# A change to a kernel

A Trainium2 kernel in Tile. Each change is traced through the code before it is run; then its result is given, and at the end why.

## The inputs

From the reference program:

~~~python
D_MODEL = 2048
BATCH = 1
SEQ = 256
DEPTH = 1
CHUNK = 64
MEM_LEN = 256
D_MIX = D_MODEL
D_POOL = D_MIX // 2
POOL_WINDOWS = (2, 4, 8, 16)
N_POOL_GROUPS = len(POOL_WINDOWS)
POOL_GROUP = D_POOL // N_POOL_GROUPS
D_GLA = D_MIX - D_POOL
GLA_HEADS = 4
GLA_DV = D_GLA // GLA_HEADS
GLA_DK = GLA_DV // 2
D_GLA_K = GLA_HEADS * GLA_DK
GLA_GATE_RANK = 16
GLA_GATE_TEMP = 16.0
XATTN_HEADS = 4
XATTN_HEAD_DIM = D_MODEL // XATTN_HEADS
D_FF = ((8 * D_MODEL // 3 + 255) // 256) * 256
RMS_EPS = 1e-6
IN_SPLITS = (D_POOL,
             D_POOL + D_GLA_K,
             D_POOL + 2 * D_GLA_K,
             D_POOL + 2 * D_GLA_K + D_GLA,
             D_POOL + 2 * D_GLA_K + 2 * D_GLA)
IN_COLS = D_POOL + 2 * D_GLA_K + 2 * D_GLA + GLA_GATE_RANK
kernel_name = "hymba_pool_gla_macaron_memxattn"
_drawn_inputs = setup_inputs
def setup_inputs(seed: int = 0) -> dict:
    key = jax.random.key(seed)
    ks = jax.random.split(key, 32)
    def dense(k, shape, fan_in):
        return jax.random.normal(k, shape, jnp.float32) * (fan_in ** -0.5)
    def gain(k, shape):
        return 1.0 + 0.02 * jax.random.normal(k, shape, jnp.float32)
    L = DEPTH
    return {
        "x": jax.random.normal(ks[0], (BATCH, SEQ, D_MODEL), jnp.float32),
        "mem": jax.random.normal(ks[1], (BATCH, MEM_LEN, D_MODEL), jnp.float32),
        "ffn1_norm": gain(ks[2], (L, D_MODEL)),
        "ffn1_w_gate": dense(ks[3], (L, D_MODEL, D_FF), D_MODEL),
        "ffn1_w_up": dense(ks[4], (L, D_MODEL, D_FF), D_MODEL),
        "ffn1_w_down": dense(ks[5], (L, D_FF, D_MODEL), D_FF),
        "mix_norm": gain(ks[6], (L, D_MODEL)),
        "w_in": dense(ks[7], (L, D_MODEL, IN_COLS), D_MODEL),
        "pool_w": dense(ks[8], (L, N_POOL_GROUPS, POOL_GROUP, POOL_GROUP), POOL_GROUP),
        "pool_scale": 1.0 + 0.1 * jax.random.normal(ks[9], (L, D_POOL), jnp.float32),
        "gla_w_a2": dense(ks[10], (L, GLA_GATE_RANK, D_GLA_K), GLA_GATE_RANK),
        "gla_b_a": 0.1 * jax.random.normal(ks[11], (L, D_GLA_K), jnp.float32),
        "gla_head_norm": gain(ks[12], (L, D_GLA)),
        "w_out": dense(ks[13], (L, D_MIX, D_MODEL), D_MIX),
        "xattn_norm": gain(ks[14], (L, D_MODEL)),
        "mem_norm": gain(ks[15], (L, D_MODEL)),
        "xattn_w_q": dense(ks[16], (L, D_MODEL, D_MODEL), D_MODEL),
        "xattn_w_kv": dense(ks[17], (L, D_MODEL, 2 * D_MODEL), D_MODEL),
        "xattn_w_o": dense(ks[18], (L, D_MODEL, D_MODEL), D_MODEL),
        "ffn2_norm": gain(ks[19], (L, D_MODEL)),
        "ffn2_w_gate": dense(ks[20], (L, D_MODEL, D_FF), D_MODEL),
        "ffn2_w_up": dense(ks[21], (L, D_MODEL, D_FF), D_MODEL),
        "ffn2_w_down": dense(ks[22], (L, D_FF, D_MODEL), D_FF),
        "final_norm": gain(ks[23], (D_MODEL,)),
    }
def setup_inputs(seed=0):
    import zlib
    import numpy as np
    out = dict(_drawn_inputs(seed))
    spreads = {}
    factors = {'ffn1_norm': 5.649,
     'mix_norm': 3.272,
     'gla_b_a': 3.692,
     'gla_head_norm': 8.0,
     'xattn_norm': 8.0,
     'mem_norm': 8.0,
     'ffn2_norm': 21.445,
     'final_norm': 8.263}
    for name, (base, spread) in spreads.items():
        noise = np.random.default_rng([zlib.crc32(name.encode()), seed]).standard_normal(out[name].shape)
        drawn = base * np.exp(spread * noise) if base else spread * noise
        out[name] = __import__('jax').numpy.asarray(drawn.astype(out[name].dtype))
    for name, factor in factors.items():
        out[name] = (out[name] * factor).astype(out[name].dtype)
    return out
~~~

## The kernel

This version passes the check below. Parts that the changes do not touch are left out, as marked.

~~~python
from contextlib import ExitStack
import concourse.bass as bass
import concourse.tile as tile
from concourse import mybir
from concourse.masks import make_identity
F32 = mybir.dt.float32
F32R = mybir.dt.float32r
AF = mybir.ActivationFunctionType
ALU = mybir.AluOpType
AX = mybir.AxisListType
PSUM = bass.MemoryType.PSUM
P = 128
D = 2048
S = 256
M = 256
FF = 5632
KT = D // P
NB = 512
# ... lines 19 to 21 left out
DV = 256
# ... lines 23 to 27 left out
class Stream:
    AHEAD = 2
    RAW = 3
    FIRST = 4
    def __init__(self):
        self.items = []
        self.units = []
        self.pending = []
        self.behind = set()
# ... lines 37 to 40 left out
    def op(self, f, after=0):
        self.pending.append((after, f))
        self._flush()
    def unit(self, load, f, split=None):
        self.items.append((len(self.units), f))
        self.units.append((load, split))
# ... lines 47 to 50 left out
    def emit(self, load, split):
        done, w, late = -1, {}, []
        for at, (u, f) in enumerate(self.items):
# ... lines 54 to 56 left out
            ahead = min(u, 1) if u < self.FIRST else self.AHEAD
            if u in self.behind:
                ahead = 1
            until = min(u + ahead, len(self.units) - 1)
            while done < until:
                done += 1
                shared = done == until and self.clump_behind(at)
                while late:
                    late.pop(0)()
                w[done], rest = split(done, self.units[done][1], shared)
                def finish(done=done, rest=rest):
                    if rest:
                        rest()
                    if done + self.RAW < len(self.units):
# ... lines 71 to 75 left out
            f(*w.pop(u))
def build(ctx, tc, I, out):
    nc = tc.nc
    st = Stream()
    head = ctx.enter_context(tc.tile_pool(name="head", bufs=1))
    main = ctx.enter_context(tc.tile_pool(name="main", bufs=1))
    wpool = ctx.enter_context(tc.tile_pool(name="wpool", bufs=1))
    const = ctx.enter_context(tc.tile_pool(name="const", bufs=1))
    tmp = ctx.enter_context(tc.tile_pool(name="tmp", bufs=1))
    psum = ctx.enter_context(tc.tile_pool(name="psum", bufs=4, space=PSUM))
    scope = {"stack": None}
    def open_scope(name, shared=None):
        def f():
            scope["shared"] = shared or {}
            scope["stack"] = ExitStack()
            scope["pool"] = scope["stack"].enter_context(
                tc.tile_pool(name=name, bufs=1, reuse_waits="tile")
            )
        return f
    def shared_tile(tag, n, dt, name, bufs):
        homes = scope["shared"].get(tag)
        if homes:
            homes.append(homes.pop(0))
            tag, size, bufs = homes[-1]
        else:
            size = n
        return scope["pool"].tile([P, size], dt, tag=tag, name=name, bufs=bufs)[:, :n]
    def close_scope():
        scope["stack"].close()
        scope["stack"] = None
    def ptile(name):
        return psum.tile([P, 2, NB], F32, tag="ps", name=name)
    def four(ps):
        return ps.rearrange("p a (b c) -> p (a b) c", c=S)
    cnt = [0]
    def uid(s):
        cnt[0] += 1
        return f"{s}{cnt[0]}"
    def ctile():
        return scope["pool"].tile([P, 2, S], F32, tag="c", name=uid("c"), bufs=2)
    def ttile():
        return shared_tile("t", 2 * S, F32, uid("t"), 3).rearrange("p (a b) -> p a b", a=2)
    LINE = 32
    def whole_lines(pool, shape, dt, tag, name, bufs=1):
# ... lines 120 to 122 left out
        t = pool.tile([shape[0], -(-n // LINE) * LINE], dt, tag=tag, name=name, bufs=bufs)[:, :n]
# ... lines 124 to 141 left out
    sums = ctl("sums", [P, 2])
    chain = ctl("chain", [P, 2, 8])
    dram = ctx.enter_context(tc.tile_pool(name="dram", bufs=1, space=bass.MemoryType.DRAM))
    X = [dram.tile([S, 2 * NB], F32, tag=f"X{b}", name=f"X{b}") for b in range(2)]
    xs = main.tile([P, KT, 2, S], F32R, tag="xs", name="xs")
    ys = main.tile([P, KT, 2, S], F32R, tag="ys", name="ys")
# ... lines 148 to 157 left out
    def rsqrt(dst, sums, n, w):
        v, r = chain[:, 0, :w], chain[:, 1, :w]
        nc.vector.tensor_scalar(
            out=v, in0=sums, scalar1=0.25 / n, scalar2=0.25 * EPS, op0=ALU.mult, op1=ALU.add
# ... lines 162 to 172 left out
    def diagonal(col):
        d = scope["pool"].tile([P, P], F32, tag="diag", name=uid("diag"), bufs=2)
# ... lines 175 to 189 left out
                dst[:, kt + j, 0, :], v[:, j, :], AF.Copy, scale=gcol(gain + kt + j)
            )
        for j in range(4):
            lo = low_scaled(dst, kt + j, v[:, j, :], gcol(gain + kt + j))
        return hi, lo
    latest = {}
    def in_turn(engine, f):
        if engine in latest:
            with tc.issue_after(latest[engine].ins):
                latest[engine] = f()
        else:
            latest[engine] = f()
    def behind_weights(f):
        with tc.issue_after(latest["vector"].ins), tc.issue_after(latest["scalar"].ins):
            return f()
    def among_weights(f):
        scalar, vector = behind_weights(f)
# ... lines 207 to 212 stand in the diff
            out=lo, in0=src, in1=f32(hi), op=ALU.subtract
        ))
    def split(hi, lo, src):
        high = nc.scalar.copy(hi, src)
        return high, nc.vector.tensor_tensor(out=lo, in0=src, in1=f32(hi), op=ALU.subtract)
    def split_pair(dst, kt, src):
        split(dst[:, kt : kt + 2, 0, :], dst[:, kt : kt + 2, 1, :], src)
    def row_squares(src, c):
        for h in range(2):
            j = tmp.tile([P, S], mybir.dt.bfloat16, tag="q", name=uid("q"))
            nc.scalar.activation(j, src[h], AF.Square, accum_out=ss[:, h, c : c + 1])
    diag, rows = {}, {}
    def finish_norm(n, spread_too=True):
        nc.vector.tensor_reduce(out=sums, in_=ss[:, :, :n], axis=AX.X, op=ALU.add)
        done = rsqrt(Rcol, sums, D, 2)
        if spread_too:
            diag["R"] = [diagonal(Rcol[:, t : t + 1]) for t in range(2)]
        return done
    def spread_norm():
# ... lines 232 to 234 left out
        R = rows["R"] = scope["pool"].tile([P, S], F32, tag="R", name=uid("R"))
        nc.vector.tensor_copy(R, ps[:, 0, :S])
    def joined(ps, dst, scale=None, first=False):
        c = ctile()
        nc.scalar.copy(c, ps[:, :, S:])
        add = nc.vector.tensor_tensor(out=dst, in0=ps[:, :, :S], in1=c, op=ALU.add)
        if first:
            latest["vector"] = add
        if scale is not None:
            nc.vector.tensor_tensor(out=dst, in0=dst, in1=bc(scale), op=ALU.mult)
    def block_a(srcs, act, evict, delays=(0, 1)):
        n_k = 4 * len(srcs)
        held = {}
        def unit(gi):
            def fn(wh, wl):
                if gi == 0:
                    held["ps"] = [ptile(uid("pa")) for _ in range(2)]
                wh, wl = (w.rearrange("p (k n) -> p k n", n=NB) for w in (wh, wl))
                for kk in range(4):
                    k = 4 * gi + kk
                    last = k == n_k - 1
                    a = act[:, k]
                    for n in range(4):
                        ps = held["ps"][n // 2][:, n % 2, :]
                        cols = slice(n * P, (n + 1) * P)
                        parts = [(ps, wh[:, kk, cols], a.rearrange("p a b -> p (a b)")),
                                 (ps[:, S:], wl[:, kk, cols], a[:, 0, :])]
                        if last:
                            parts.reverse()
                        for i, (o, w, x) in enumerate(parts):
                            nc.tensor.matmul(
                                o, w, x, start=k == 0 and i == 0, stop=last and i == 1
# ... lines 267 to 272 left out
    def products(ps, act, k, h, wh, wl, first, last):
        tok = slice(h * P, (h + 1) * P)
        parts = [(act[:, k, 0, tok], wh), (act[:, k, 0, tok], wl), (act[:, k, 1, tok], wh)]
        for i, (a, w) in enumerate(parts):
            latest["product"] = nc.tensor.matmul(
                ps, a, w, start=first and i == 0, stop=last and i == 2
            )
    def block_t(srcs, act, evict, delays=(0, 0), amid=None):
        n_k = 2 * len(srcs)
        held = {}
        def unit(gi):
            def fn(wh, wl):
                if gi == 0:
                    held["ps"] = [ptile(uid("pt")) for _ in range(2)]
                wh, wl = (w.rearrange("p (k j n) -> p k j n", j=2, n=NB) for w in (wh, wl))
                quarters = [(j, kk) for j in range(2) for kk in range(2)]
                if amid is not None and gi == 0:
                    quarters.sort(key=lambda q: q[1])
                for n, (j, kk) in enumerate(quarters):
                    if amid is not None and n == (1 if gi else 3):
                        amid(gi)
                    k = 2 * gi + kk
                    for h in range(2):
                        products(held["ps"][j][:, h, :], act, k, h, wh[:, kk, j], wl[:, kk, j],
                                 k == 0, k == n_k - 1)
            return fn
        for gi, src in enumerate(srcs):
# ... lines 300 to 305 stand in the diff
        def __init__(self, name, act, pairs, over, room, where=None):
            self.name, self.act, self.pairs, self.over = name, act, pairs, over
            self.room, self.where, self.own = room, where or {}, where is None
        def make(self, g):
            act, i = self.act, self.pairs.index(g)
            n = 3 if self.over else 4
            if self.own and (i == 0 or i >= self.room):
                room, tag = (self.room, self.name) if i == 0 else (1, f"{self.name}{i}")
                t = scope["pool"].tile([P, room * 6 * P], F32R, tag=tag, name=uid(tag))
                held = min(len(self.pairs), self.room) if i == 0 else 1
                t = t[:, : held * 2 * n * P].rearrange("p (g a n s) -> p g a n s", a=2, n=n, s=P)
                self.where.update({i + k: t[:, k] for k in range(held)})
            own = self.where[i]
            a, k = jtile(), slice(2 * g, 2 * g + 2)
            nc.vector.tensor_tensor(
                out=a.rearrange("p (k s) -> p k s", k=2), in0=f32(act[:, k, 0, :]),
                in1=f32(act[:, k, 1, :]), op=ALU.add,
            )
            a = a.rearrange("p (n s) -> p n s", n=4)
            p11, p21, p12, p22 = (a[:, m] for m in range(4))
            nc.vector.tensor_tensor(out=p11, in0=p11, in1=p21, op=ALU.subtract)
            nc.vector.tensor_tensor(out=p21, in0=p22, in1=p21, op=ALU.subtract)
            nc.vector.scalar_tensor_tensor(
                out=p22, in0=p11, scalar=-1.0, in1=p22, op0=ALU.mult, op1=ALU.subtract
            )
            added = nc.vector.tensor_tensor(out=p12, in0=p12, in1=p22, op=ALU.add)
            split(own[:, 0], own[:, 1], a[:, 4 - n :])
            if self.over:
                split(act[:, 2 * g, 0, P:], act[:, 2 * g, 1, P:], p11)
            return None, added
        def parts(self, g):
            i, n = self.pairs.index(g), 3 if self.over else 4
            t = [[self.where[i][:, p, m] for p in range(2)] for m in range(n)]
            return [[self.act[:, 2 * g, p, P:] for p in range(2)]] + t if self.over else t
    SHARE = 768
    def low_parts(lo, src, hi, shared):
        n = lo.shape[1] - (SHARE if shared else 0)
        in_turn("vector", lambda: nc.vector.tensor_tensor(
            out=lo[:, :n], in0=src[:, :n], in1=f32(hi[:, :n]), op=ALU.subtract
        ))
        if shared:
            rest = nc.gpsimd.tensor_tensor(
                out=lo[:, n:], in0=src[:, n:], in1=f32(hi[:, n:]), op=ALU.subtract
            )
            tc.add_manual_dep(
                rest.ins, latest["vector"].ins.name,
                mybir.DependencyInfo(mybir.DependencyClass.Sync, mybir.DependencyReason.DATA),
                reason="between VectorE's sums",
            )
# ... lines 355 to 375 stand in the diff
        low_parts(tl, t, th, shared)
        return [[x.rearrange("p (b n) -> p b n", n=NB) for x in (th, tl, rh, rl)]], None
    def seven(banks, act, sums, g, fresh, ends, weights, order):
        th, tl, rh, rl = weights
        k0, k1, lo, hi = 2 * g, 2 * g + 1, slice(0, P), slice(P, S)
        a11, a12, a22 = ([act[:, k, p, t] for p in range(2)] for k, t in ((k0, lo), (k1, lo), (k1, hi)))
        s3, n1, n4, s2 = sums.parts(g)
        table = {
            "P1": (a11, rh[:, 0], rl[:, 0]), "P3": (n4, rh[:, 1], rl[:, 1]),
            "P2": (a12, rh[:, 2], rl[:, 2]), "P5": (n1, th[:, 0], tl[:, 0]),
            "P7": (s3, th[:, 1], tl[:, 1]), "P6": (s2, th[:, 2], tl[:, 2]),
            "P4": (a22, th[:, 3], tl[:, 3]),
        }
        for n in order:
            (a, b), wh, wl = table[n]
            for j, (x, w) in enumerate(((a, wh), (a, wl), (b, wh))):
                nc.tensor.matmul(
                    banks[n], x, w, start=n in fresh and j == 0, stop=n in ends and j == 2
                )
    def parts_tile():
        return scope["pool"].tile([P, 4, NB], F32, tag="sg", name=uid("sg"), bufs=2)
    def block_s(srcs, act, sums, order, evict, merge=None, sevens=None, late=0, home=parts_tile,
                more=False, amid=None, behind=None):
        sevens = [g for g in order if g in (sevens or sums.pairs)]
        held, seen = {"banks": {}}, set()
# ... lines 401 to 412 left out
        def unit_s(g):
            def fn(weights):
                if g == sevens[0]:
# ... lines 416 to 418 left out
                seen.update(fresh)
                ends = ("P1", "P5", "P6", "P7") if g == sevens[-1] else ()
# ... lines 421 to 426 left out
                seven(held["banks"], act, sums, g, fresh, ends, weights, order)
            return fn
        def unit_p(g):
            def fn(wh, wl):
                open_whole()
                wh, wl = (w.rearrange("p (k j n) -> p k j n", j=2, n=NB) for w in (wh, wl))
                def half(j):
                    for h in range(2):
                        n = names[j, h]
                        for kk in range(2):
                            products(held["banks"][n], act, 2 * g + kk, h, wh[:, kk, j],
                                     wl[:, kk, j], n not in seen and kk == 0,
                                     g == order[-1] and kk == 1 and (not more or j == h == 1))
                        seen.add(n)
                before = behind and behind.get(order.index(g))
                with ExitStack() as stack:
                    for j in (1, 0):
                        if before and j == before[0]:
                            stack.enter_context(tc.issue_after(before[1]().ins))
                        half(j)
            return fn
        def combine():
            e = held["e"] = home()
# ... lines 450 to 455 left out
            last = nc.vector.tensor_tensor(out=e[:, 3], in0=b[:, 1], in1=e[:, 1], op=ALU.add)
            if merge is not None:
                merge(e[:, 2:4], e[:, 0:2])
            return None, last
        def join(j):
# ... lines 461 to 464 left out
            among_weights(lambda: (None, nc.vector.tensor_tensor(
# ... lines 466 to 468 left out
        for at, g in enumerate(order):
            if g in sevens:
                st.unit(srcs[g], unit_s(g), split_seven)
                if g == sevens[-1]:
                    st.op(combine if merge else clump(lambda: among_weights(combine)), late)
            else:
                st.unit(srcs[g], unit_p(g))
            if at in (amid or {}):
                amid[at]()
# ... lines 478 to 480 left out
    def block_b(srcs, act, evict, delay=0):
        n_k = 4 * len(srcs)
        held = {}
        def unit(gi):
            def fn(wh, wl):
                if gi == 0:
                    held["ps"] = ptile(uid("pb"))
                wh, wl = (w.rearrange("p (k n) -> p k n", n=NB) for w in (wh, wl))
                for kk in range(4):
                    k = 4 * gi + kk
                    for h in range(2):
                        products(held["ps"][:, h, :], act, k, h, wh[:, kk], wl[:, kk],
# ... lines 493 to 501 left out
    def wblock(w, n0, k0=0, nk=KT):
        def src(k):
            return lambda raw: wload(raw.rearrange("p (k n) -> p k n", n=NB), w, k, 4, n0)
        return [src(k0 + k) for k in range(0, nk, 4)]
    loaded = []
    def wwide(w, n0, k0=0, nk=KT):
        def src(k):
            def load(raw):
                raw = raw.rearrange("p (k n) -> p k n", n=2 * NB)
                if len(loaded) < 3:
                    for kk in range(2):
                        parts = (0, NB) if not loaded else (0,)
                        for c in parts:
                            n = 2 * NB // len(parts)
                            wload(raw[:, kk : kk + 1, c : c + n], w, k + kk, 1, n0 + c, n)
                else:
                    wload(raw, w, k, 2, n0, 2 * NB)
                next(first_loads, None)
                loaded.append(1)
            return load
        return [src(k0 + k) for k in range(0, nk, 2)]
    def wtwo(wa, wb, n0, k0=0, nk=KT):
        def src(k):
            def load(raw):
                raw = raw.rearrange("p (k j n) -> p k j n", j=2, n=NB)
                for j, w in enumerate((wa, wb)):
                    wload(raw[:, :, j, :], w, k, 2, n0)
            return load
        return [src(k0 + k) for k in range(0, nk, 2)]
    def gain_columns(names, queue):
        t = rows["gain"] = scope["pool"].tile([P, P], F32, tag="gain", name=uid("gain"), bufs=2)
        if len(names) > 1:
            nc.gpsimd.memset(t, 0.0)
        for name, at, n in names:
            queue.dma_start(t[at : at + n, :], I[name].rearrange("o (k p) -> (o k) p", p=P))
    def turn_gains(lo, hi):
# ... lines 538 to 541 left out
        if lo == 0:
            latest["vector"] = copied
    xrows = {}
    def x_tile(b):
        xrows[b] = scope["pool"].tile([P, 2, 2 * NB], F32, tag="sg", name=uid("x"), bufs=2)
# ... lines 547 to 551 left out
        at = (c % 4) * S
# ... lines 553 to 564 left out
    def x_chunk(c):
# ... lines 566 to 572 left out
        for j in range(2):
            rows["parts", c, j] = split_scaled(xs, k + j, v[:, j, :], gcol(G_FFN1 + k + j))
        if c:
            latest["scalar"], latest["vector"] = rows["parts", c, 1]
# ... lines 577 to 580 left out
    def x_squares(c):
        with tc.issue_after(rows["parts", c, 1][0].ins):
# ... lines 583 to 599 left out
    def residual(scale, b, last=1):
        def evict(j, ps):
# ... lines 602 to 605 left out
            if j == last:
# ... lines 607 to 624 left out
    def fold(c, gain):
# ... lines 626 to 632 left out
        def parts():
            return split_four(xs, 4 * c, v, gain)
        among_weights(parts) if c >= 2 else parts()
        for h in range(2):
            q = tmp.tile([P, NB], F32, tag="j", name=uid("j"))
            nc.scalar.activation(q, x[:, h], AF.Square, accum_out=ss[:, h, c : c + 1])
    class IntoX:
        def __init__(self, pairs, after, orders, sevens, over=True, room=2, folds=(1, 1, 1, 1)):
            self.sums, self.folds = Sums("ye", ys, pairs, over, room), folds
            self.after, self.orders, self.sevens = after, orders, sevens
        def make_sums(self, after=None):
            for g, n in zip(self.sums.pairs, after or self.after):
                st.op(lambda g=g: among_weights(lambda: self.sums.make(g)), n)
    WHOLE = IntoX((0, 4), (2, 5), ((1, 2, 3, 5, 0, 6, 4, 7), (1, 2, 0, 3, 4, 5, 6, 7)),
                  ((0, 4), (0, 4)))
    MIXED = IntoX((0, 4), (1, 4), ((1, 2, 3, 6, 0, 5, 4, 7), (1, 2, 3, 0, 4, 5, 6, 7)),
                  ((0, 4), (0, 4)), room=2, folds=(1, 1, 2, 2))
    OUTPUT = IntoX((0, 4, 6), (0, 4, 9), ((1, 2, 3, 5, 0, 6, 4, 7), (1, 2, 0, 3, 4, 5, 6, 7)),
                   ((0, 4), (0, 4, 6)), room=3, folds=(1, 1, 2, 2))
# ... lines 652 to 658 stand in the diff
            if way.sevens[b]:
                block_s(cols, act, way.sums, way.orders[b], residual(scale, b, 0),
# ... lines 661 to 671 stand in the diff
    PAIRS, ORDER = (0, 2, 4, 6), (0, 1, 2, 3, 4, 6, 5, 7)
    CLEAR = 7
    def ffn(wg, wu, wd, down, amid=None, end=None):
        gate = {}
        x_sums = Sums("xe", xs, PAIRS, True, 4)
        def hidden():
            e = scope["pool"].tile([P, 4, NB], F32, tag="sg", name=uid("sg"), bufs=2)
            return {0: e[:, 2:4], 1: e[:, 0:2]}
        def ev_gate(j, c, fresh):
            if fresh and fresh == 1 + j:
                gate["new"] = hidden()
            g = gate["new"][j] if fresh else c
            gate[j] = g
            for h in range(2):
                nc.scalar.activation(g[:, h, :], c[:, h, :], AF.Silu, scale=Rcol[:, h : h + 1])
        def late_up(held, j, c):
            behind_weights(lambda: ev_up(j, c, held))
        def ev_up(j, c, held=gate):
# ... lines 690 to 695 left out
        def turn(g, k, queued=False):
            v = rows_turned(g)
            parts = lambda: split(ys[:, k : k + 4, 0, :], ys[:, k : k + 4, 1, :], v)
            among_weights(parts) if queued else parts()
        for i, g in enumerate(PAIRS):
            st.op(lambda g=g: among_weights(lambda: x_sums.make(g)), (2, 4, 6, 8)[i])
        for lo, n in FF_PARTS:
            whole = n == KT // 4
            for b in range(0, n - 1, 2):
                n0 = (lo + b) * NB
                if lo == b == 0:
                    block_t(wwide(wg, n0), xs, lambda j, ps: ev_gate(j, ps, 1), amid=amid)
                else:
                    block_s(wwide(wg, n0), xs, x_sums, ORDER, lambda j, c: ev_gate(j, c, 0))
                held, up = {}, {}
                into_down = whole and b
                if into_down:
                    st.behind.add(len(st.units) - 1)
                block_s(wwide(wu, n0), xs, x_sums, ORDER, up.__setitem__, late=1)
                st.op(lambda held=held: held.update(gate))
# ... lines 716 to 724 left out
            if n % 2:
# ... lines 726 to 731 left out
                block_s(wtwo(wu, wg, (lo + n - 1) * NB), xs, x_sums, ORDER, both)
# ... lines 733 to 737 left out
    st.op(lambda: spare_transposes(4))
    for c in range(8):
        st.op(lambda c=c: x_squares(c), min(c + 1, 6))
    def first_factor():
        nc.scalar.activation(chain[:, 1, 0:2], invc[:, 0:2], AF.Sqrt)
        done = finish_norm(8, False)
        return nc.scalar.activation(sums, Rcol, AF.Silu), done
    st.op(lambda: among_weights(first_factor), 6)
    st.op(more_gains, 14)
    st.op(lambda: turn_gains(G_MIX, G_END), 35)
    def in_ys(i):
        t = ys[:, 2 * i : 2 * i + 2].rearrange("p k a s -> p (k a s)")
        return t.rearrange("p (a n s) -> p a n s", a=2, n=4)
    qk_sums = Sums("qe", xs, (1, 3, 5), False, 3, {0: in_ys(6), 1: in_ys(7), 2: in_ys(5)})
    def down_first(wd, k0, nk, last, way):
        way.make_sums()
        if last:
# ... lines 755 to 766 stand in the diff
        t = whole_lines(scope["pool"], shape, F32, tag or name, uid(name), bufs)
        mix[name] = t
        return t
    def mixer_constants():
        keep = mt("keep", [P, S])
        nc.gpsimd.memset(keep, 1.0)
        for c in range(S // CH):
            nc.gpsimd.memset(keep[:, c * CH : c * CH + 1], 0.0)
        wa2 = mt("wa2", [32, H * DK])
        for i in range(2):
            nc.sync.dma_start(wa2[16 * i : 16 * i + 16, :], I["gla_w_a2"][0])
    st.op(mixer_constants, 2)
    def pair_of_m4():
        mt("m4", [P, 8 * S])
    def m4(i):
        return mix["m4"][:, 4 * S * i : 4 * S * (i + 1)]
    def as_four(t):
# ... lines 784 to 798 left out
    def means(g):
# ... lines 800 to 816 left out
        split_pair(ys, POOLED[g], src[:, :, PAD:])
    def load_pool(raw):
        nc.sync.dma_start(
            raw.rearrange("p (g t d) -> p g t d", g=4, t=2),
            I["pool_w"][0].rearrange("g (t p) d -> p g t d", p=P),
        )
    def pool_unit(wh, wl):
        wh, wl = (w.rearrange("p (g t d) -> p g t d", g=4, t=2) for w in (wh, wl))
        for at, g in enumerate((1, 2, 3, 0)):
# ... lines 826 to 828 left out
            for dt in range(2):
                parts = [(w, ct, a) for ct in range(2) for w, a in ((wh, 0), (wl, 0), (wh, 1))]
                for n, (w, ct, a) in enumerate(parts):
                    nc.tensor.matmul(
                        ps[:, dt, :], w[:, g, ct, dt * P : (dt + 1) * P],
                        ys[:, POOLED[g] + ct, a, :], start=n == 0, stop=n == 5,
                    )
            mix["pp", g] = ps
    def pool_out(g):
        for dt in range(2):
            last = split_scaled(ys, 2 * g + dt, mix["pp", g][:, dt, :], gcol(G_PS + 2 * g + dt))
        return last
    def load_a(raw):
        nc.sync.dma_start(
            raw[:, : KT * 16].rearrange("p (k c) -> p k c", c=16),
            w_in[:, 8 * NB :].rearrange("(k p) c -> p k c", p=P),
        )
    def split_a(w, raw):
        src = raw[:, : KT * 16].rearrange("p (k c) -> p k c", c=16)
# ... lines 848 to 850 left out
    def a_unit(w):
        ps = mix["pa"] = ptile(uid("pa"))
        w = w.rearrange("p (k c) -> p k c", c=P)
        for k in range(KT):
            nc.tensor.matmul(
                ps[:, 0, :], w[:, k, :], xs[:, k].rearrange("p a b -> p (a b)"),
# ... lines 857 to 865 left out
    def decay_logits():
        v = four(ptile(uid("pz")))
        for h in range(H):
            last = nc.tensor.matmul(
# ... lines 870 to 872 left out
        z, e = (as_four(m4(i)) for i in range(2))
# ... lines 874 to 878 left out
        return last
    def decay():
# ... lines 881 to 894 left out
        latest["vector"] = nc.vector.tensor_tensor(
# ... lines 896 to 909 left out
    def ev_qk(j, c):
# ... lines 911 to 922 left out
    def wide_home(tag="v"):
        t = mt("rows", [P, 4 * LINES if tag == "kq" else 4 * NB], tag)
        return t[:, : 4 * NB].rearrange("p (a n) -> p a n", a=4)
    def v_home():
        mix["v"] = wide_home()
        return mix["v"]
    def kq_home():
        return wide_home("kq")
# ... lines 931 to 934 left out
        j, at = divmod(col, NB)
# ... lines 936 to 943 left out
    def queries(h):
# ... lines 945 to 947 left out
        QD = mix["QD", h] = m4(h % 2)
        at = QD_AT
# ... lines 950 to 958 left out
        q, kd, QD, at = mix["q"][:, h, :], mix["k"][:, h, :], mix["QD", h], QD_AT
# ... lines 960 to 970 left out
    def attend(h):
# ... lines 972 to 981 left out
        if h % 2 == 0:
            if h == 0:
                pair_of_m4()
            mix["oz", h // 2] = as_four(m4(h // 2))
# ... lines 986 to 993 left out
    def head_norms():
# ... lines 995 to 1002 left out
        among_weights(lambda: (None, rsqrt(mix["r"], pn[:, 0, : 2 * H], DV, 2 * H)))
        nc.scalar.activation(mt("warm", [P, 2 * H]), mix["r"], AF.Silu)
    def ev_g(j, c):
        for t in range(2):
            nc.scalar.activation(c[:, t, :], c[:, t, :], AF.Silu, scale=Rcol[:, t : t + 1])
            for i in range(2):
                of = c[:, t, i * DV : (i + 1) * DV]
                at = 2 * (2 * j + i) + t
                nc.scalar.activation(of, of, AF.Copy, scale=mix["r"][:, at : at + 1])
        mix["gate", j] = c
    def gate(b):
        v = rows_turned(mix["gate", b])
        mix["turned", b] = rows["turned"]
        for p in range(2):
            h, t = 2 * b + p, ttile()
            for vt in range(2):
                nc.vector.scalar_tensor_tensor(
                    out=t[:, vt, :], in0=mix["oz", b][:, 2 * p + vt, :],
                    scalar=gcol(G_HN + 2 * h + vt), in1=v[:, 2 * p + vt, :],
                    op0=ALU.mult, op1=ALU.mult,
                )
            split_pair(ys, 8 + 2 * h, t)
    ORDER_IN = (0, 2, 4, 1, 5, 3, 6, 7)
    st.op(query_rows, 3)
# ... lines 1027 to 1037 stand in the diff
        head_squares(h)
    def scores_of(*hs):
        for h in hs:
            st.op(lambda h=h: scores(h))
    def queries_of(*hs):
        for h in hs:
            st.op(lambda h=h: behind_weights(lambda: queries(h)))
    block_s(wwide(w_in, 0), xs, qk_sums, ORDER_IN, ev_pool, home=wide_home,
            behind={0: (0, decay_logits)}, sevens=(1, 3),
            amid={4: lambda: queries_of(0, 1), 6: lambda: scores_of(0, 1)})
    for f, h, after in (
        (queries, 2, 1), (scores, 2, 1), (queries, 3, 1), (scores, 3, 1), (lambda _: turn_pool(), None, 2),
        (means, 1, 5), (means, 2, 6), (means, 3, 7), (means, 0, 8),
# ... lines 1051 to 1059 stand in the diff
    def pool_amid():
        st.unit(load_pool, pool_unit)
        for g in (1, 2, 3, 0):
            st.op(lambda g=g: among_weights(lambda: pool_out(g)))
    block_s(wwide(w_in, 6 * NB), xs, qk_sums, ORDER_IN, ev_g, home=kq_home, amid={6: pool_amid})
    st.behind.add(len(st.units) - 1)
    for b in (1, 0):
        st.op(lambda b=b: gate(b), 1)
    st.op(close_scope, 1)
    OUT_HOMES = {"T": [("kv", D, 2)], "xh": [("kv", D, 2), ("att", 3 * NB, 2)],
                 "xl": [("att", 3 * NB, 2), ("PT", D, 1)]}
    Q_HOMES = {"T": [("sg", D, 2)], "xh": [("att", 3 * NB, 2)],
               "xl": [("PT", D, 1), ("att", 3 * NB, 2)]}
    KV_TURNS = [("att", 3 * NB, 2)] * 2 + [("att", 3 * NB, 2), ("kv", D, 2), ("att", 3 * NB, 2)] * 3
    KV_HOMES = {"T": [("sg", D, 2)], "xh": KV_TURNS, "xl": KV_TURNS}
    def homes(of):
        return lambda: scope.update(shared={tag: list(of[tag]) for tag in of})
    st.op(open_scope("s_x"), 1)
    st.op(homes(OUT_HOMES), 1)
    xa = {}
    def xt(name, shape, dt=F32, tag=None, bufs=1):
        t = whole_lines(scope["pool"], shape, dt, tag or name, uid(name), bufs)
        xa[name] = t
        return t
    def mem_in():
        for h in range(2):
            t = xt(f"mem{h}", [P, D], tag="kv", bufs=2)
# ... lines 1087 to 1090 left out
    def mem_norm():
        nc.vector.tensor_reduce(out=sums, in_=ss, axis=AX.X, op=ALU.add)
        rsqrt(Rm, sums, D, 2)
        for h in range(2):
            nc.vector.tensor_scalar_mul(xa[f"mem{h}"], xa[f"mem{h}"], Rm[:, h : h + 1])
    def mem_fold(c):
# ... lines 1097 to 1103 left out
        split_four(xs, 4 * c, v, G_MEM)
    MIXED.make_sums()
    into_x(I["w_out"][0], ys, 1.0, G_X, spread_too=False, way=MIXED,
           behind={2: (1, lambda: mix["turned", 0])})
    st.op(homes(Q_HOMES))
    st.op(mem_in, 2)
    for c in range(4):
        st.op(lambda c=c: behind_weights(lambda: mem_squares(2 * c, 2 * c + 2)), c + 3)
    st.op(lambda: behind_weights(mem_norm), 7)
    w_q, w_kv, w_o = I["xattn_w_q"][0], I["xattn_w_kv"][0], I["xattn_w_o"][0]
    q_sums, Q_ORDER = Sums("ye", xs, (4, 5), True, 2), ((0, 1, 2, 3, 6, 4, 5, 7),
                                                        (0, 1, 4, 2, 5, 3, 6, 7))
    Q_SEVENS = ((4,), (4, 5))
    kv_sums = Sums("ye", xs, (0, 4, 2), True, 3)
    KEY_ORDER, KV_ORDER = (1, 5, 2, 0, 3, 6, 4, 7), (1, 5, 3, 0, 6, 4, 2, 7)
    held = {}
# ... lines 1120 to 1125 left out
    def turn_Q(b, j):
        k = 8 * b + 4 * j
        split(ys[:, k : k + 4, 0, :], ys[:, k : k + 4, 1, :], rows_turned(held["Q", b, j]))
    def turn_K(h):
        v = rows_turned(held["K", h])
        K = xa["K", h] = xt("K", [P, 4, 2, M], F32R, tag="kv", bufs=2)
        split(K[:, :, 0, :], K[:, :, 1, :], v)
    def ev_V(b):
        def evict(j, c):
            V = xa["V", 2 * b + j] = xt("V", [P, 2, 2, XHD], F32R, tag="kv", bufs=2)
            split(V[:, :, 0, :], V[:, :, 1, :], c)
        return evict
    def logits(h):
        ps = ptile(uid("pl"))
        for t in range(2):
            tok = slice(t * P, (t + 1) * P)
            parts = [(d, a, b) for d in range(4) for a, b in ((0, 0), (0, 1), (1, 0))]
            for i, (d, a, b) in enumerate(parts):
                nc.tensor.matmul(
                    ps[:, t, :M], ys[:, 4 * h + d, a, tok], xa["K", h][:, d, b, :],
                    start=i == 0, stop=i == 11,
                )
        nm, sm = xt("nm", [P, 2], bufs=2), xt("sm", [P, 2], bufs=2)
        nc.vector.tensor_reduce(out=nm, in_=ps[:, :, :M], axis=AX.X, op=ALU.max, negate=True)
        pr = xa["P", h] = xt("P", [P, 2, M], bufs=2)
# ... lines 1151 to 1163 left out
                    ps[:, mtile, t * P : (t + 1) * P], xa["P", h][:, t, mtile * P : (mtile + 1) * P], ident
# ... lines 1165 to 1171 left out
    def values(h):
        for p in range(2):
# ... lines 1174 to 1182 left out
            split_pair(ys, 4 * h + 2 * p, ps[:, :, :S])
# ... lines 1184 to 1187 left out
    for g, after in zip(q_sums.pairs, (3, 7)):
        st.op(lambda g=g: among_weights(lambda: q_sums.make(g)), after)
    for b in range(2):
        block_s(wwide(w_q, b * 2 * NB), xs, q_sums, Q_ORDER[b], ev_Q(b), sevens=Q_SEVENS[b])
# ... lines 1192 to 1196 left out
    st.op(homes(KV_HOMES))
    for g, after in zip(kv_sums.pairs, (0, 2, 5)):
        st.op(lambda g=g: among_weights(lambda: kv_sums.make(g)), after)
    for b in range(2):
        block_s(wwide(w_kv, b * 2 * NB), xs, kv_sums, KV_ORDER if b else KEY_ORDER,
                lambda j, c, b=b: held.__setitem__(("K", 2 * b + j), c),
                sevens=() if b else (0, 4))
# ... lines 1204 to 1209 left out
        block_s(wwide(w_kv, D + b * 2 * NB), xs, kv_sums, KV_ORDER, ev_V(b))
        for h in (2 * b, 2 * b + 1):
            st.op(lambda h=h: values(h), 1)
    st.op(homes(OUT_HOMES))
    OUTPUT.make_sums()
    into_x(w_o, ys, 1.0, G_FFN2, spread_too=False)
    st.op(close_scope, 1)
    st.op(open_scope("s_ffn2"), 1)
    fin = {}
    def last_gain():
        t = scope["pool"].tile([P, 4 * 6 * P], F32, tag="xe", name="gB")
        fin["gB"] = t[:, :D]
        nc.sync.dma_start(fin["gB"], I["final_norm"].partition_broadcast(P))
    def down_last(wd, k0, nk, last, way):
        if last:
            down_end(wd, k0, nk, way)
        else:
            way.make_sums()
            into_x(wd, ys, 0.5, None, k0, nk, way=way)
    def end_parts(b):
        def home():
            n = (4 * 6 * P, 4 * NB)[b]
            t = scope["pool"].tile([P, n], F32, tag=("xe", "T")[b], name=uid("eb"))
            return t[:, : 4 * NB].rearrange("p (a n) -> p a n", a=4)
        return home
    END_ORDER = ((1, 2, 3, 0, 4), (1, 2, 0, 3, 4))
    def down_end(wd, k0, nk, way):
        acc_ps, kept = {}, []
        def mm(b, k, h, wh, wl):
            wh, wl = (w.rearrange("p (k j n) -> p k j n", j=2, n=NB) for w in (wh, wl))
            for j in range(2):
# ... lines 1241 to 1243 left out
                if (nb, h) == (3, 1):
                    with tc.issue_after(latest["product"].ins):
                        for i in range(2):
                            for kk in range(2):
                                products(last_part(i), ys, k + kk, h, wh[:, kk, j, columns(i)],
                                         wl[:, kk, j, columns(i)], kk == 0, kk == 1)
                    continue
                for kk in range(2):
                    products(acc_ps[nb][:, h, :], ys, k + kk, h, wh[:, kk, j], wl[:, kk, j],
                             b == 0 and kk == 0, kk == 1)
                if h == 0:
                    update(nb, h)
# ... lines 1256 to 1261 left out
        def end_unit(b):
            def fn(wh, wl):
                kept.append((wh, wl))
                mm(b, nk - 2, 0, wh, wl)
            return fn
        def gained(nb, h):
            if (nb // 2, h) not in fin:
                t = scope["pool"].tile([P, 3 * NB], F32, tag=("xh", "xl")[nb // 2], name=uid("O"), bufs=2)
                fin[nb // 2, h] = t[:, : 2 * NB]
            return fin[nb // 2, h][:, nb % 2 * NB : (nb % 2 + 1) * NB]
        def update(nb, h):
            xn = x_cols(nb * NB, NB)[:, h]
            return nc.vector.scalar_tensor_tensor(
                out=xn, in0=acc_ps[nb][:, h, :], scalar=0.5, in1=xn, op0=ALU.mult, op1=ALU.add
            )
# ... lines 1277 to 1295 left out
        def in_order(ins):
            return tc.keep_in_program_order(ins)
        def row_factor(h, between=None):
            t, r = sums[:, h : h + 1], Rcol[:, h : h + 1]
# ... lines 1300 to 1317 left out
        def all_but_last(h):
            t = sums[:, h : h + 1]
# ... lines 1320 to 1323 left out
        def finish(engine, h, at, n, queue=nc.sync):
# ... lines 1325 to 1338 left out
        def second_half():
            act, dve, half = nc.scalar, nc.vector, NB // 2
            mm(0, nk - 2, 1, *kept[0])
            row_factor(0, lambda: in_order(update(0, 1)))
# ... lines 1343 to 1345 left out
            in_order(update(1, 1))
# ... lines 1347 to 1350 left out
            in_order(update(2, 1))
# ... lines 1352 to 1361 left out
            finish(act, 1, 0, NB)
            finish(act, 1, NB, NB, nc.scalar)
            finish(dve, 1, 3 * NB, NB)
        def ready_sqrt():
            tc.keep_in_program_order(nc.scalar.activation(sums, Rcol, AF.Sqrt))
        st.op(ready_sqrt, 8)
        st.op(last_gain, 7)
        for b in range(2):
            st.op(lambda b=b: fetch_x(b), 1 + 2 * b)
        for b in range(2):
            into = lambda j, ps: acc_ps.__setitem__(2 + j, ps)
            block_s(wwide(wd, b * 2 * NB, k0, nk - 2), ys, way.sums, END_ORDER[b],
                    into if b else residual(0.5, 0, None), early_parts(0.5, b), (0,),
                    home=end_parts(b), more=b == 1)
        for b in range(2):
            st.unit(wwide(wd, b * 2 * NB, k0 + nk - 2, 2)[0], end_unit(b))
            if b == 0:
                st.op(lambda: update(3, 1))
# ... lines 1380 to 1391 stand in the diff
            wpool.tile([P, 4 * NB], F32R, tag=t, name=f"{t}{u}", bufs=st.AHEAD + 1)
            for t in (("wh",) if own else ("wh", "wl"))
        ]
        if own:
            own(parts[0], raw)
            return parts, None
        hi, lo = parts
        step = {0: NB, 1: 2 * NB, 2: 2 * NB}.get(u, 4 * NB)
        for c in range(0, 4 * NB, step):
            part = slice(c, c + step)
            if u == 0 and c in (step, 2 * step):
                latest["scalar"] = rows["parts", 0, c // step - 1][0]
            if step < 4 * NB:
                split_weights(hi[:, part], lo[:, part], raw[:, part])
            else:
                in_turn("scalar", lambda: nc.scalar.copy(hi, raw))
                low_parts(lo, raw, hi, shared)
        return (hi, lo), None
    open_scope("s_ffn1")()
# ... lines 1411 to 1415 left out
_INS = ['x', 'mem', 'ffn1_norm', 'ffn1_w_gate', 'ffn1_w_up', 'ffn1_w_down', 'mix_norm', 'w_in',
# ... lines 1417 to 1438 left out
~~~

## The check

Each version is built for the chip and then run in the instruction-level simulator with its race detector on. The run must end, and the outputs must be finite and agree with the reference within bounds. A version can fail by a data race, a semaphore race, a deadlock, NaN or inf, wrong values, a read of memory that it has not written, or a refusal by the build. The simulator fills memory that was never written with NaN and refuses most reads of bytes that still belong to an earlier tile. Tile gives a tile its slot at its first write; tiles of one tag take their slots in the order in which the code first writes them, while other ready work may be reordered; a deadlock over slots is found when the kernel is built. The race detector takes semaphore waits and drains, with what follows from them, as order. Queue order serves between TensorE's matmuls and transposes, except in the row-tile case below; on another engine it does not order a compute instruction's write after an earlier compute instruction's read, whatever the distance. It also counts as data races, when nothing orders them, two engines on one PSUM bank and 32-partition quadrant, reads included; two matmuls from different row tiles of one tiling mode into one bank and quadrant; and two Pool instructions in which different Q7 cores both read or both write the same 16 partitions, the cores being counted from each operand's start partition. A wait on an engine's compute instruction covers its earlier compute instructions. Most reads of SBUF or PSUM bytes last written under another tensor's name are refused, padding included.

## Change 1, to the kernel above

~~~diff
--- before.py
+++ after.py
@@ -207,6 +207,9 @@
         latest["vector"] = vector
         if scalar is not None:
             latest["scalar"] = scalar
+    def behind_sums(f):
+        with tc.issue_after(latest["sums"].ins):
+            f()
     def split_weights(hi, lo, src):
         in_turn("scalar", lambda: nc.scalar.copy(hi, src))
         in_turn("vector", lambda: nc.vector.tensor_tensor(
@@ -300,6 +303,7 @@
             st.unit(src, unit(gi))
         for j in range(2):
             st.op(lambda j=j: evict(j, held["ps"][j]), delays[j])
+    raws = {}
     def jtile():
         return tmp.tile([P, NB], F32, tag="j", name=uid("j"))
     class Sums:
@@ -355,21 +359,28 @@
     def clump(f):
         f.clump = True
         return f
-    def split_seven(u, raw, shared):
-        t = shared_tile("T", 4 * NB, F32, f"T{u}", 1)
+    block_sums = {}
+    def sum_blocks(u):
+        raw = raws[u]
+        t = block_sums[u] = shared_tile("T", 4 * NB, F32, f"T{u}", 1)
         w = raw.rearrange("p (b n) -> p b n", n=NB)
         v = t.rearrange("p (b n) -> p b n", n=NB)
-        th, tl = (
-            wpool.tile([P, 4 * NB], F32R, tag=n, name=f"{n}{u}", bufs=st.AHEAD + 1)
-            for n in ("wh", "wl")
-        )
-        rh, rl = (shared_tile(n, 3 * NB, F32R, f"{n}{u}", 2) for n in ("xh", "xl"))
         for o, a, b in (
             (v[:, 0:2], w[:, 1:3], w[:, 0:1].to_broadcast([P, 2, NB])),
             (v[:, 2], v[:, 0], w[:, 2]),
             (v[:, 3], v[:, 2], w[:, 3]),
         ):
             in_turn("vector", lambda: nc.vector.tensor_tensor(out=o, in0=a, in1=b, op=ALU.add))
+        latest["sums"] = latest["vector"]
+    def split_seven(u, raw, shared):
+        if u not in block_sums:
+            sum_blocks(u)
+        t = block_sums.pop(u)
+        th, tl = (
+            wpool.tile([P, 4 * NB], F32R, tag=n, name=f"{n}{u}", bufs=st.AHEAD + 1)
+            for n in ("wh", "wl")
+        )
+        rh, rl = (shared_tile(n, 3 * NB, F32R, f"{n}{u}", 2) for n in ("xh", "xl"))
         split_weights(rh, rl, raw[:, NB:])
         for c in (slice(0, 2 * NB), slice(2 * NB, 4 * NB)):
             in_turn("scalar", lambda: nc.scalar.copy(th[:, c], t[:, c]))
@@ -652,7 +663,7 @@
     REST = IntoX((0,), (2,), ((1, 2, 3, 4, 0, 5), None), ((0,), ()), False)
     END = IntoX((0,), None, None, None)
     def into_x(w, act, scale, gain=None, k0=0, nk=KT, spread_too=True, src=None, way=OUTPUT,
-               spread_at=3, behind=None):
+               spread_at=3, behind=None, sums_of=None):
         for b in range(2):
             st.op(lambda b=b: fetch_x(b, src), 2)
             cols = wwide(w, b * 2 * NB, k0, nk)
@@ -661,11 +672,14 @@
                         early_parts(scale, b), way.sevens[b], behind=None if b else behind)
             else:
                 block_t(cols, act, residual(scale, b))
+            if b and sums_of:
+                st.op(lambda u=len(st.units) + sums_of: sum_blocks(u), way.folds[2])
             if gain is not None:
                 for j in range(2):
                     st.op(lambda c=2 * b + j: fold(c, gain), way.folds[2 * b + j])
         if gain is not None:
-            st.op(lambda: finish_norm(4, spread_too), way.folds[3] + 1)
+            norm = lambda: finish_norm(4, spread_too)
+            st.op((lambda: behind_sums(norm)) if sums_of else norm, way.folds[3] + 1)
             if spread_too:
                 st.op(spread_norm, spread_at)
     FF_PARTS = ((0, 4), (4, 4), (8, 3))
@@ -755,12 +769,12 @@
             for g, after in zip(qk_sums.pairs[:2], (9, 11)):
                 st.op(lambda g=g: among_weights(lambda: qk_sums.make(g)), after)
         into_x(wd, ys, 0.5, G_MIX if last else None, k0, nk, src=None if k0 else I["x"][0],
-               way=way, spread_at=7)
+               way=way, spread_at=7, sums_of=3 if last else None)
     ffn(I["ffn1_w_gate"][0], I["ffn1_w_up"][0], I["ffn1_w_down"][0], down_first,
         amid_first)
-    st.op(close_scope, 1)
+    st.op(close_scope)
     MIX_HOMES = {"T": [("T", D, 1)], "xh": [("xh", 3 * NB, 1)], "xl": [("xl", 3 * NB, 1)]}
-    st.op(open_scope("s_mix", MIX_HOMES), 1)
+    st.op(open_scope("s_mix", MIX_HOMES))
     w_in = I["w_in"][0]
     mix = {}
     def mt(name, shape, tag=None, bufs=1):
@@ -1027,11 +1041,16 @@
     def low_rank():
         st.unit(load_a, a_unit, split_a)
         st.op(ev_a)
-    block_s(wwide(w_in, 2 * NB), xs, qk_sums, ORDER_IN, ev_qk, home=wide_home, amid={6: low_rank},
-            sevens=(1, 3))
+    def raw_parts_in(high, low):
+        of = {n: [(n, 3 * NB, 1), home, (n, 3 * NB, 1)] for n, home in (("xh", high), ("xl", low))}
+        return lambda: scope["shared"].update(of)
+    def third_sums():
+        st.op(lambda: among_weights(lambda: qk_sums.make(5)))
+    st.op(raw_parts_in(("v", 4 * NB, 1), ("m4", 8 * S, 1)))
+    block_s(wwide(w_in, 2 * NB), xs, qk_sums, (0, 2, 4, 1, 6, 3, 5, 7), ev_qk, home=wide_home,
+            amid={3: third_sums, 6: low_rank})
     st.op(lambda: turn_qk(1), 1)
     st.op(lambda: turn_qk(0), 2)
-    st.op(lambda: among_weights(lambda: qk_sums.make(5)), 2)
     st.op(decay, 2)
     def head(h):
         attend(h)
@@ -1051,9 +1070,6 @@
         (head, 0, 9), (head, 1, 9), (head, 2, 10), (head, 3, 10), (lambda _: head_norms(), None, 15),
     ):
         st.op(lambda f=f, h=h: f(h), after)
-    def raw_parts_in(high, low):
-        of = {n: [(n, 3 * NB, 1), home, (n, 3 * NB, 1)] for n, home in (("xh", high), ("xl", low))}
-        return lambda: scope["shared"].update(of)
     st.op(raw_parts_in(("v", 4 * NB, 1), ("m4", 8 * S, 1)))
     block_s(wwide(w_in, 4 * NB), xs, qk_sums, ORDER_IN, ev_v, home=v_home)
     st.op(raw_parts_in(("v", 4 * NB, 1), ("kq", 4 * LINES, 1)))
@@ -1380,12 +1396,11 @@
         st.op(second_half)
     ffn(I["ffn2_w_gate"][0], I["ffn2_w_up"][0], I["ffn2_w_down"][0], down_last, end=END)
     st.op(close_scope)
-    raws = {}
     def load(u):
         raws[u] = wpool.tile([P, 4 * NB], F32, tag="raw", name=f"raw{u}", bufs=st.RAW)
         st.units[u][0](raws[u])
     def split_unit(u, own, shared):
-        raw = raws.pop(u)
+        raw = raws[u]
         if own is split_seven:
             return split_seven(u, raw, shared)
         parts = [
~~~

### Trace

1. The hunks, in order.
- `behind_sums(f)`: new; runs `f` under `issue_after(latest["sums"].ins)`.
- `raws = {}` moves up so that helpers can read it.
- `sum_blocks(u)` takes over the T allocation and three adds of `split_seven`; `split_seven` pops the result.
- `into_x` gains `sums_of`: an op `sum_blocks(len(st.units)+3)` after delay `folds[2]`, and `finish_norm` under `behind_sums`.
- `down_first` passes `sums_of=3` when last; closing `s_ffn1` and opening `s_mix` go from delay 1 to 0.
- The first w_in block (columns `2 * NB`) has order (0,2,4,1,6,3,5,7), all three pairs as sevens, `third_sums` at place 3, and `raw_parts_in(v, m4)` before it. The later `make(5)` is gone.
- `raws.pop(u)` becomes `raws[u]`.

2. Unit arithmetic. Let U be the first w_in unit. The lambda's default is evaluated after the second down block has registered its units, so u = U+3. Order place 3 is g = 1, a seven. The pending delay of 1 puts the op after unit U. Item U has `ahead` 2, so U+2 is split and U+3 is not. With RAW = 3, U+3 is loaded once U is finished. `split_seven(U+3)` runs ahead of item U+1, after `sum_blocks`, and finds the entry. The index closes. Keeping the raw handle in the dictionary adds no access.

3. Does `latest["sums"]` exist before `finish_norm`? The last down part has six pairs, which fits REST: folds (1,1,1,1). `sum_blocks` is at delay 1 and `finish_norm` at 2. This closes.

4. `third_sums` after U+3: `make(5)` reads xs 10 and 11, in chunk 2, folded at delay 1. It writes `in_ys(5)` = ys 10:12, whose last down-projection read is in U-1. Its reader is g = 5 at place 6. `over` is False, so four parts per pair agree with `parts`. This closes.

5. Does the early close of `s_ffn1` break the folds, if their x tiles come from the scope pool? The passing OUTPUT call has folds at delay 2 and a close at delay 1, so tiles are read after a close there; a release depends on all accessors. What is new is the order: `sum_blocks` writes T of `s_mix` first, and `fold(2)` and `fold(3)` then go through `among_weights`, behind `latest["vector"]`, which is the last of those adds. If T lies over an `s_ffn1` tile that the folds still read, T waits for those reads, and the folds' VectorE instructions wait for T; a cycle would need the reads of that tile to wait for T too. The layout of the two pools is not printed, so this remains possible and undecided.

6. PSUM. `ptile` has 4 slots of 2 banks, and seven products need all four. `spread_norm` has delay 7 and lands after U+6, ahead of `combine`, which is registered after the unit of place 6. Previously `combine` stood after place 5. The spread matmul now has to wait for a slot that `combine` frees. `combine` depends on earlier matmuls and not on the spread, and other ready work may overtake. No cycle is shown; this is only a delay.

7. Homes in the first block. `shared_tile` rotates and takes the former head. The xh sequence is xh, v, xh; the xl sequence is xl, m4, xl. U+3 takes xh/xl, U+5 takes v/m4, U+6 takes xh/xl. The result home `wide_home()` in tag v comes after U+5 in code order and waits for its matmuls. After three turns the list is back at its start.

8. Homes in the second block, `block_s(wwide(w_in, 0), ...)`, with sevens (1, 3). No `raw_parts_in` or `homes` op stands between the two blocks; the next reset is before `w_in, 4 * NB`. Before the change this block used `MIX_HOMES`, a single home for each. Now place 3 (g = 1) takes xh/xl and place 5 (g = 3) takes v/m4. Tag v holds the first block's rows, turned at delays 1 and 2, so it can be freed. Tag m4 needs its own count.

9. Who holds m4 in the second block? `decay_logits` at place 0 writes `m4(0)` and `m4(1)`. `queries(0)` and `queries(1)` after place 4 use `m4(h % 2)`, `scores` reads QD after place 6, and heads 2 and 3 follow in the third block. The split of place 5 is emitted at item place 3, between the decay and the queries. If `mix["m4"]` is one tile throughout, the xl tile waits for its release, which depends on the queries and scores. `scores(0)` and `scores(1)` need a PSUM slot, but all four are held until `combine`, which needs the matmuls of place 5, which need xl. That is a closed cycle.

10. Could the queries take a fresh m4 tile? The printed call of `pair_of_m4()` is in `attend` for h == 0, after the third block's xl has borrowed the tag. Lines 945 to 947 at the head of `queries` are left out, and so is the first allocation. The old second block lent m4 to nobody, so nothing required a renewal there, and the diff adds none. The first block has a similar exposure if its m4 allocation comes before the split of U+5; that line is not shown.

11. Does the new sum order change values? The same adds are issued on VectorE from the same raw tile, and xs pair 5 is complete before its sums. No wrong value or unwritten read is found.

12. Weighing. The most serious fault is that rotating homes remain in force for the second w_in block, putting an xl tile into the single m4 home between two uses of the live m4 tile. It rests on `queries` not renewing that tile, which the printed code favours but does not prove. The T tile ahead of the folds is a second possible cycle. Both would be found as slots that never become free when the kernel is built. The forecast is a deadlock, with room left for a pass if the left-out lines renew m4.

Verdict before the run: it deadlocks (chance of passing: 36 in 100).

### Result

The version deadlocked.

~~~text
DeadlockException: Deadlock detected!
Tile u195_5965 (needed by I-5966, InstMemset from kernel.py::807) is waiting for a slot of tag 'kq' of pool 's_mix' (bufs=1); all of that tag's slots are held by kq177_5537.
Tile raw149_5655 (needed by I-5656, InstDMACopy from kernel.py::510) is waiting for a slot of tag 'raw' of pool 'wpool' (bufs=3); all of that tag's slots are held by raw146_5497, raw147_5561, raw148_5616.
Tile xl146_5649 (needed by I-5651, InstTensorTensor from kernel.py::215) is waiting for a slot of tag 'm4' of pool 's_mix' (bufs=1); all of that tag's slots are held by m4176_5518.
If the tiles on a line above must be live at the same time, raise bufs= for their tag or give some of them another tag.
  line 1451, in kernel: nc = program({name: arrays[f"in_{name}"].shape for name in _INS})
  line 1444, in program: with tile.TileContext(nc, schedule_with_timeline_sim=True) as tc, ExitStack() as ctx:
~~~

## Trying a fix

Steps 8 and 9 found this fault: `xl146` is place 5 of the second w_in block and waits for `m4`, held by `m4176_5518`; the `kq` and `raw149` waits likely follow. The repair must restore single homes before that block; `MIX_HOMES` itself was overwritten by `update`.

~~~diff
--- before.py
+++ after.py
@@ -1062,4 +1062,5 @@
         for h in hs:
             st.op(lambda h=h: behind_weights(lambda: queries(h)))
+    st.op(lambda: scope["shared"].update(xh=[("xh", 3 * NB, 1)], xl=[("xl", 3 * NB, 1)]))
     block_s(wwide(w_in, 0), xs, qk_sums, ORDER_IN, ev_pool, home=wide_home,
             behind={0: (0, decay_logits)}, sevens=(1, 3),
~~~

The new op stands before unit 141. Splits up to 142 are then done, and the sevens at 144 and 146 come later, so both take `xh` and `xl`, as before the change. Unit 138, the last seven of the first block, is already split. No tile is added. A race or a slot cycle hidden behind this one, around the early T tile or the spread, remains possible but less likely than a pass. Chance of passing: 77 in 100.

The patched version passed the check.

The run confirms that restoring the single homes removes the deadlock; the early T tile and the spread pass the same check. It does not test the `raw149` and `kq` waits apart, and the patched version was not run on a chip. The patch cures the fault: the borrowed homes stay in the first, third and fourth w_in blocks, and the second goes back to the single homes that it had before the change. No other printed place needs the same mend.

## Why change 1 failed

A slot is freed only after every accessor of its holder, so no later user of the holder may have to wait for the borrower's write. This follows from the message and the code. Before the change the third w_in block was the first to borrow, so nothing was lent while the decay and the first queries shared their tile.

On a chip. The build stops while the instructions are being ordered, so no program exists and nothing reaches a chip.

The trace in hindsight. The forecast of a deadlock was right. Steps 8 and 9 decided it: rotating homes left in force, and the xl of place 5 put into m4, with its split emitted before the queries.

Step 9 closes its cycle through PSUM slots and `scores`. A shorter edge was printed: `queries_of` uses `behind_weights`, so the queries already stand behind that split. The message names no PSUM slot.

Step 10 rested on left-out lines about renewal; the message shows the holder still in its slot. The second cycle considered in step 5, T ahead of the folds, is not reported, and the patched version keeps that order and passes. It also keeps the PSUM delay of step 6 and the unit arithmetic of step 2.

To carry over. When a change lends a live tag's slot as a rotating home, or installs such a list earlier, follow the list through every later block until its next reset. For each borrower, check whether its early-emitted write falls between two uses of the holder, and whether those later uses wait for that write, by queue order or by what they need.
